# A change to a kernel

A Trainium2 kernel in Tile for eight cores. Each change is traced through the code before it is run; then its result is given, and at the end why.

## The inputs

From the reference program:

~~~python
D_MODEL = 1024
BATCH = 1
SEQ = 1024
DEPTH = 1
CHUNK = 128
SG_HEADS = 8
SG_WIDTH = D_MODEL
SG_HEAD_DIM = SG_WIDTH // SG_HEADS
CV_WIDTH = D_MODEL
CV_K = 31
FFN_DIM = 2816
FFN_K = 3
EPS = 1e-6
IN_COLS = 2 * SG_WIDTH + 2 * CV_WIDTH + 2 * D_MODEL
kernel_name = "hybrid_gmlp_conformer_convffn_encoder"
_drawn_inputs = setup_float32
def setup_float32(seed: int = 0) -> dict:
    key = jax.random.key(0)
    ks = jax.random.split(key, 20)
    f32 = jnp.float32
    L, D = DEPTH, D_MODEL
    def nrm(k, shape, scale):
        return jax.random.normal(k, shape, f32) * scale
    return {
        "x": jax.random.normal(ks[0], (BATCH, SEQ, D), f32),
        "norm1_g": 1.0 + nrm(ks[1], (L, D), 0.02),
        "w_in": nrm(ks[2], (L, D, IN_COLS), D ** -0.5),
        "sg_ln_g": 1.0 + nrm(ks[3], (L, SG_WIDTH), 0.02),
        "sg_ln_b": nrm(ks[4], (L, SG_WIDTH), 0.02),
        "sg_w": nrm(ks[5], (L, SG_HEADS, CHUNK, CHUNK), CHUNK ** -0.5),
        "sg_b": 1.0 + nrm(ks[6], (L, SG_HEADS, CHUNK), 0.1),
        "w_a_out": nrm(ks[7], (L, SG_WIDTH, D), SG_WIDTH ** -0.5),
        "cv_dw_w": nrm(ks[8], (L, CV_K, CV_WIDTH), CV_K ** -0.5),
        "cv_dw_b": nrm(ks[9], (L, CV_WIDTH), 0.02),
        "cv_ln_g": 1.0 + nrm(ks[10], (L, CV_WIDTH), 0.02),
        "cv_ln_b": nrm(ks[11], (L, CV_WIDTH), 0.02),
        "w_b_out": nrm(ks[12], (L, CV_WIDTH, D), CV_WIDTH ** -0.5),
        "w_o": nrm(ks[13], (L, D, D), D ** -0.5),
        "norm2_g": 1.0 + nrm(ks[14], (L, D), 0.02),
        "w_up": nrm(ks[15], (L, D, 2 * FFN_DIM), D ** -0.5),
        "ffn_dw_w": nrm(ks[16], (L, FFN_K, FFN_DIM), FFN_K ** -0.5),
        "ffn_dw_b": nrm(ks[17], (L, FFN_DIM), 0.02),
        "w_down": nrm(ks[18], (L, FFN_DIM, D), FFN_DIM ** -0.5),
        "final_g": 1.0 + nrm(ks[19], (D,), 0.02),
    }
def setup_float32(seed=0):
    import zlib
    import numpy as np
    out = dict(_drawn_inputs(seed))
    spreads = {}
    factors = {'norm1_g': 3.482,
     'sg_ln_g': 8.0,
     'sg_ln_b': 8.0,
     'cv_dw_b': 18.937,
     'cv_ln_g': 62.352,
     'cv_ln_b': 64.0,
     'norm2_g': 12.288,
     'ffn_dw_b': 16.894,
     'final_g': 8.047,
     'sg_b': 3.819}
    for name, (base, spread) in spreads.items():
        noise = np.random.default_rng([zlib.crc32(name.encode()), seed]).standard_normal(out[name].shape)
        drawn = base * np.exp(spread * noise) if base else spread * noise
        out[name] = __import__('jax').numpy.asarray(drawn.astype(out[name].dtype))
    for name, factor in factors.items():
        out[name] = (out[name] * factor).astype(out[name].dtype)
    return out
def setup_inputs():
    return {k: jnp.asarray(v).astype(jnp.bfloat16) for k, v in setup_float32(0).items()}
~~~

## The kernel

This version passes the check below. Lines that stand in the diff are not repeated here, as marked.

~~~python
from contextlib import ExitStack
import concourse.bass as bass
import concourse.tile as tile
from concourse import mybir
from concourse.masks import make_identity
BF = mybir.dt.bfloat16
F32 = mybir.dt.float32
ACT = mybir.ActivationFunctionType
OP = mybir.AluOpType
ALL = ("core_a", "core_b", "hbm")
GROUPS = [list(range(8))]
P = 128
EPS = 1e-6
MB = [128, 128, 96]
def input_shard_spec():
    return {
        "cv_dw_w": (None, None, ALL),
        "cv_dw_b": (None, ALL),
        "ffn_dw_w": (None, None, ALL),
        "ffn_dw_b": (None, ALL),
        "x": (None, ALL, None),
    }
def kernel(tc: tile.TileContext, ins: dict, outs: list) -> None:
    nc = tc.nc
    out = outs[0]
    V, A, G, PE, SP = nc.vector, nc.scalar, nc.gpsimd, nc.tensor, nc.sync
    pid = SP.partition_id()
    with ExitStack() as ctx:
# ... lines 29 to 36 stand in the diff
            return ov.tile(list(shape), dt, name=name, offset=int(kb * 1024))
# ... lines 38 to 71 stand in the diff
        SP.dma_start(out=sgw[:], in_=ins["sg_w"][0].rearrange("h i j -> i h j"))
        sgb = T([1, 1024], BF, "sgb")
        SP.dma_start(out=sgb[:], in_=ins["sg_b"][0].rearrange("h i -> (h i)").unsqueeze(0))
        gB, bB = O([P, 1024], BF, "gB", 22.5), O([P, 1024], BF, "bB", 24.5)
        SP.dma_start(out=gB[:], in_=ins["sg_ln_g"].broadcast_to([P, 1024]))
        SP.dma_start(out=bB[:], in_=ins["sg_ln_b"].broadcast_to([P, 1024]))
        cg, cb, g2 = (T([P, 8], BF, n) for n in ("cg", "cb", "g2"))
        for t, n in ((cg, "cv_ln_g"), (cb, "cv_ln_b"), (g2, "norm2_g")):
            SP.dma_start(out=t[:], in_=ins[n][0].rearrange("(k p) -> p k", p=P))
        wa, wb, wo = (T([P, 8, 1024], BF, n) for n in ("wa", "wb", "wo"))
        def load_rows(w, name):
            v = ins[name][0].rearrange("(r p) c -> p r c", p=P)
# ... lines 84 to 157 stand in the diff
                s = sems.pop()
                n = cc.remote_dma_broadcast_einops(dst, src, remote_sem=s, **kw)
                cc.wait_inc(s, n, acquire=[dst])
            def a2a(dst, src):
                send(dst, src, rearrange="R p S f -> S p R f")
            def ag(dst, src):
                send(dst, src, repeat="R p f -> S p R f")
            def rstd(ssq, n):
                t = rot.tile([P, 1], F32, name="rs_t")
                if n == 2:
                    G.tensor_scalar(t[:], ssq[:, 0:1], ssq[:, 1:2], EPS, OP.add, OP.add)
                else:
                    G.tensor_scalar(t[:], ssq[:, 0:1], EPS, None, OP.add)
# ... lines 171 to 210 stand in the diff
                    PE.matmul(
                        pm[:].rearrange("p (r t) -> p r t", r=4),
                        win_ag[:, k, gi, :],
                        nr[:, t * 4 : (t + 1) * 4, k, :],
# ... lines 215 to 235 stand in the diff
                    PE.matmul(pm[:], nr[:, c, k, :], w[:, k, :], start=(k == 0), stop=(k == 7))
# ... lines 237 to 243 stand in the diff
                pc = MM()
                for i in range(8):
                    for b in range(4):
                        PE.matmul(
                            pc[32 * b : 32 * b + 32, :],
                            cw[:, b * 8 + i, :],
                            X[:, b, i + t * 512 : i + t * 512 + 512],
                            start=(i == 0),
                            stop=(i == 7),
                            tile_position=(0, 32 * b),
                        )
                sl = slice(t * 4, t * 4 + 4)
                pv = pc[:].rearrange("p (s t) -> p s t", s=4)
                A.activation(csend[:, sl, :], pv, ACT.Identity, bias=cvb[:, 0:1])
# ... lines 258 to 265 stand in the diff
                PE.matmul(pstat[:, s, 1:2], csq[:, s, :], ones[:, 0:1], start=True, stop=True)
# ... lines 267 to 277 stand in the diff
                V.bn_stats(st[:, i, :], vr[:, 1024 + i * 512 : 1536 + i * 512])
            V.bn_aggr(mv[:], st[:])
            rv = rstd(mv[:, 1:2], 1)
            vn = T([P, 1024], BF, "vn")
# ... lines 282 to 287 stand in the diff
                for j in range(4):
                    h = i * 4 + j
                    o = pm[:, j * P : (j + 1) * P]
# ... lines 291 to 323 stand in the diff
            V.tensor_tensor(sm[:, 2:3], sm[:, 0:1], sm[:, 0:1], OP.mult)
# ... lines 325 to 339 stand in the diff
                V.tensor_tensor(cn[:, sl, :], cn[:, sl, :], rb[:, 1:2, :].to_broadcast([P, 4, P]), OP.subtract)
                for r in range(q * 4, q * 4 + 4):
                    A.activation(ct[:, r, :], cn[:, r, :], ACT.Tanh, bias=cbh[:, r : r + 1], scale=cgh[:, r : r + 1])
                    V.tensor_scalar(cy[:, r, :], cn[:, r, :], cgh[:, r : r + 1], cbh[:, r : r + 1], OP.mult, OP.add)
                for r in range(q * 4, q * 4 + 4, 2):
# ... lines 345 to 428 stand in the diff
                for i in range(2):
                    for r in range(8):
                        PE.matmul(
                            py[i][:],
                            arecv[b][:m, r, :],
                            wd[b][:m, r, i * 512 : (i + 1) * 512],
                            start=(b == 0 and r == 0),
                            stop=(b == 2 and r == 7),
                        )
# ... lines 438 to 450 stand in the diff
~~~

## The check

Each version is built for the chip and then run in the instruction-level simulator with its race detector on. The run must end, and the outputs must be finite and agree with the reference within bounds. A version can fail by a data race, a semaphore race, a deadlock, NaN or inf, wrong values, a read of memory that it has not written, or a refusal by the build. The simulator fills memory that was never written with NaN and refuses most reads of bytes that still belong to an earlier tile. Tile gives a tile its slot at its first write; tiles of one tag take their slots in the order in which the code first writes them, while other ready work may be reordered; a deadlock over slots is found when the kernel is built. The race detector takes semaphore waits and drains, with what follows from them, as order. Queue order serves between TensorE's matmuls and transposes, except in the row-tile case below; on another engine it does not order a compute instruction's write after an earlier compute instruction's read, whatever the distance. It also counts as data races, when nothing orders them, two engines on one PSUM bank and 32-partition quadrant, reads included; two matmuls from different row tiles of one tiling mode into one bank and quadrant; and two Pool instructions in which different Q7 cores both read or both write the same 16 partitions, the cores being counted from each operand's start partition. A wait on an engine's compute instruction covers its earlier compute instructions. Most reads of SBUF or PSUM bytes last written under another tensor's name are refused, padding included.

## Change 1, to the kernel above

~~~diff
--- before.py
+++ after.py
@@ -29,8 +29,8 @@
         sb = ctx.enter_context(tc.sbuf_pool(name="sb", bufs=1))
         ov = ctx.enter_context(tc.sbuf_pool(name="ov", bufs=1))
         rot = ctx.enter_context(tc.sbuf_pool(name="rot", bufs=2))
-        ps = ctx.enter_context(tc.psum_pool(name="ps", bufs=7))
-        pst = ctx.enter_context(tc.psum_pool(name="pst", bufs=1))
+        ps = ctx.enter_context(tc.psum_pool(name="ps", bufs=6))
+        pst = ctx.enter_context(tc.psum_pool(name="pst", bufs=2))
         def T(shape, dt, name):
             return sb.tile(list(shape), dt, name=name)
         def O(shape, dt, name, kb):
@@ -38,34 +38,37 @@
         def MM(shape=(P, 512)):
             return ps.tile(list(shape), F32, tag="mm", name="mm")
         def TP():
-            return pst.tile([P, 8, P], BF, tag="tp", name="tp")
+            return pst.tile([P, 4, P], BF, tag="tp", name="tp")
         nrecv = T([P, 8, 1024], BF, "nrecv")
         uvrecv = T([P, 8, 256], BF, "uvrecv")
         grecv = T([P, 8, 256], BF, "grecv")
         crecv = T([P, 8, P], BF, "crecv")
         srecv = T([P, 8, 2], F32, "srecv")
+        r1c = T([P, 8, 1], F32, "r1c")
+        rrow = T([1, 8, 2, P], BF, "rrow")
         arecv = [T([P, 8, P], BF, f"arecv{b}") for b in range(3)]
-        recvs = [nrecv, uvrecv, grecv, crecv, srecv, *arecv]
+        recvs = [nrecv, uvrecv, grecv, crecv, srecv, r1c, rrow, *arecv]
         w_in = ins["w_in"]
         xo = T([P, 1024], BF, "xo")
         for i in range(2):
             SP.dma_start(out=xo[:, i * 512 : (i + 1) * 512], in_=ins["x"][0, :, i * 512 : (i + 1) * 512])
         g1 = T([P, 8], BF, "g1")
-        A.dma_start(out=g1[:], in_=ins["norm1_g"][0].rearrange("(k p) -> p k", p=P))
+        SP.dma_start(out=g1[:], in_=ins["norm1_g"][0].rearrange("(k p) -> p k", p=P))
         win_ag = O([P, 8, 2, P], BF, "win_ag", 0)
         win_uv = O([P, 8, 256], BF, "win_uv", 4)
         win_gg = O([P, 8, 256], BF, "win_gg", 8)
         def wslice(c0, n, k0, k1):
             return w_in[0, k0 * P : k1 * P, bass.ds(pid * n + c0, n)].rearrange("(k p) c -> p k c", p=P)
-        for gi, c0 in ((1, 3072), (0, 2048)):
-            SP.dma_start(out=win_ag[:, :, gi, :], in_=wslice(c0, 128, 0, 8))
         for k0 in (0, 4):
-            SP.dma_start(out=win_uv[:, k0 : k0 + 4, :], in_=wslice(0, 256, k0, k0 + 4))
+            for gi, c0 in ((1, 3072), (0, 2048)):
+                SP.dma_start(out=win_ag[:, k0 : k0 + 4, gi, :], in_=wslice(c0, 128, k0, k0 + 4))
         taps = T([32, P], BF, "taps")
         G.memset(taps[:], 0.0)
         SP.dma_start(out=taps[0:31, :], in_=ins["cv_dw_w"][0])
         cvb = T([P, 1], BF, "cvb")
         SP.dma_start(out=cvb[:], in_=ins["cv_dw_b"].rearrange("o c -> c o"))
+        for k0 in (0, 4):
+            SP.dma_start(out=win_uv[:, k0 : k0 + 4, :], in_=wslice(0, 256, k0, k0 + 4))
         for k0 in (0, 4):
             SP.dma_start(out=win_gg[:, k0 : k0 + 4, :], in_=wslice(4096, 256, k0, k0 + 4))
         sgw = O([P, 8, P], BF, "sgw", 20.5)
@@ -84,74 +87,28 @@
             for r in range(8):
                 SP.dma_start(out=w[:, r, :], in_=v[:, r, :])
         load_rows(wa, "w_a_out")
-        load_rows(wb, "w_b_out")
-        load_rows(wo, "w_o")
-        wup = T([P, 8, 704], BF, "wup")
-        for k0 in range(0, 8, 2):
-            for i in range(2):
-                SP.dma_start(
-                    out=wup[:, k0 : k0 + 2, i * 352 : (i + 1) * 352],
-                    in_=ins["w_up"][0, k0 * P : (k0 + 2) * P, bass.ds(pid * 352 + i * 2816, 352)].rearrange(
-                        "(k p) c -> p k c", p=P
-                    ),
-                )
-        fw, fb = T([P, 3, 3], BF, "fw"), T([P, 3], BF, "fb")
-        for b in range(3):
-            m = MB[b]
-            SP.dma_start(out=fw[:m, b, :], in_=ins["ffn_dw_w"][0, :, b * P : b * P + m].rearrange("k c -> c k"))
-            SP.dma_start(out=fb[:m, b : b + 1], in_=ins["ffn_dw_b"][:, b * P : b * P + m].rearrange("o c -> c o"))
-        fg = T([P, 1024], BF, "fg")
-        SP.dma_start(out=fg[:], in_=ins["final_g"][:].unsqueeze(0).broadcast_to([P, 1024]))
-        wd = [T([P, 8, 1024], BF, "wd0"), wa, None]
-        wdv = ins["w_down"][0].rearrange("(r f) c -> f r c", r=8)
-        def load_wd(b):
-            for r in range(8):
-                SP.dma_start(out=wd[b][: MB[b], r, :], in_=wdv[b * P : b * P + MB[b], r, :])
-        load_wd(0)
+        warm = T([P, 512], BF, "warm")
+        V.memset(warm[:], 0.0)
+        wact = T([P, 1], F32, "wact")
+        V.memset(wact[:], 0.0)
+        A.activation(wact[:], wact[:], ACT.Gelu_apprx_tanh)
         ident = T([P, P], BF, "ident")
         make_identity(nc, ident[:])
+        mhalf = T([P, 1], F32, "mhalf")
+        G.memset(mhalf[:], -0.5)
+        ones = T([P, P], BF, "ones")
+        G.memset(ones[:], 1.0)
         identf = T([P, P], F32, "identf")
         V.tensor_copy(identf[:], ident[:])
-        ones = T([P, P], BF, "ones")
-        G.memset(ones[:], 1.0)
-        onesf = T([P, P], F32, "onesf")
-        G.memset(onesf[:], 1.0)
         hT = O([P, 1056], BF, "hT", 26.5)
         G.memset(hT[:, 0:15], 0.0)
         G.memset(hT[:, 1039:1056], 0.0)
-        e4 = T([P, 32], BF, "e4")
-        for j in range(4):
-            V.tensor_copy(e4[32 * j : 32 * j + 32, :], ident[32 * j : 32 * j + 32, 32 * j : 32 * j + 32])
-        wsc = MM((P, 4, 8))
-        for b in range(4):
-            for j in range(4):
-                PE.matmul(
-                    wsc[32 * j : 32 * j + 32, b, :],
-                    taps[:, 32 * b : 32 * b + 32],
-                    ident[0:32, 8 * j : 8 * j + 8],
-                    start=True,
-                    stop=True,
-                    tile_position=(0, 32 * j),
-                )
-        cw = T([P, 32, 32], BF, "cw")
-        V.scalar_tensor_tensor(
-            cw[:],
-            e4[:].unsqueeze(1).to_broadcast([P, 32, 32]),
-            0.5,
-            wsc[:].rearrange("p b i -> p (b i)").unsqueeze(2).to_broadcast([P, 32, 32]),
-            OP.mult,
-            OP.mult,
-        )
-        g1f, g2f = T([P, 8], F32, "g1f"), T([P, 8], F32, "g2f")
-        V.tensor_copy(g1f[:], g1[:])
-        G.tensor_copy(g2f[:], g2[:])
-        cgh, cbh = T([P, 8], F32, "cgh"), T([P, 8], F32, "cbh")
-        V.tensor_scalar(cgh[:], cg[:], 0.5, None, OP.mult)
-        V.tensor_scalar(cbh[:], cb[:], 0.5, None, OP.mult)
-        mhalf = T([P, 1], F32, "mhalf")
-        G.memset(mhalf[:], -0.5)
+        def warmup(n):
+            pm = MM()
+            for _ in range(n):
+                PE.matmul(pm[:], warm[:, 0:P], warm[:], start=True, stop=True)
         NAG = 4
-        nsems = 2 * NAG + 4 + 3 + 2
+        nsems = 2 * NAG + 3 + 4 + 3 + 2
         with tc.collective(replica_groups=GROUPS, shared_outs=[t[:] for t in recvs], sems=nsems) as cc:
             sems = list(cc.sems)
             def send(dst, src, **kw):
@@ -171,40 +128,83 @@
                 r = rot.tile([P, 1], F32, name="rs_r")
                 G.tensor_tensor(r[:], t[:], mhalf[:], OP.pow)
                 return r
-            def sumsq(src, dst, eng):
-                if eng is A:
-                    junk = rot.tile([P, 512], BF, name="junk")
-                    A.activation(junk[:], src, ACT.Square, scale=1.0 / 32, accum_out=dst)
-                else:
-                    junk = rot.tile([P, 512], BF, name="junkv")
-                    V.scalar_tensor_tensor(junk[:], src, 1.0 / 1024, src, OP.mult, OP.mult, accum_out=dst)
-            def norm_T_ag(src, ssq, g, nn, nsend):
-                r = rstd(ssq, 2)
-                V.tensor_scalar(nn[:, 0:512], src[:, 0:512], r[:], None, OP.mult)
-                A.activation(nn[:, 512:1024], src[:, 512:1024], ACT.Copy, scale=r[:])
+            def sumsq(src, dst):
+                junk = rot.tile([P, 512], BF, name="junk")
+                A.activation(junk[:], src, ACT.Square, scale=1.0 / 32, accum_out=dst)
+            nsend = T([P, 8, P], BF, "nsend")
+            nfl = nsend[:].rearrange("p a b -> p (a b)")
+            def transposes(src, h):
                 tp = TP()
-                for k in range(8):
-                    PE.transpose(tp[:, k, :], nn[:, k * P : (k + 1) * P], ident[:])
-                for q in range(NAG):
-                    for k in range(q * 8 // NAG, (q + 1) * 8 // NAG):
-                        if k % 2 == 0:
-                            V.tensor_scalar(nsend[:, k, :], tp[:, k, :], g[:, k : k + 1], None, OP.mult)
-                        else:
-                            A.activation(nsend[:, k, :], tp[:, k, :], ACT.Copy, scale=g[:, k : k + 1])
-                    sl = slice(q * 1024 // NAG, (q + 1) * 1024 // NAG)
-                    ag(nrecv[:, :, sl], nsend[:].rearrange("p a b -> p (a b)")[:, sl])
+                for k in range(4):
+                    PE.transpose(tp[:, k, :], src[:, (h * 4 + k) * P : (h * 4 + k + 1) * P], ident[:])
+                return tp
+            def send_T(src, g, h):
+                tp = transposes(src, h)
+                n = NAG // 2
+                w = 4 // n
+                for q in range(n):
+                    k0 = h * 4 + q * w
+                    V.tensor_tensor(
+                        nsend[:, k0 : k0 + w, :],
+                        tp[:, q * w : (q + 1) * w, :],
+                        g[:, k0 : k0 + w].unsqueeze(2).to_broadcast([P, w, P]),
+                        OP.mult,
+                    )
+                    sl = slice(k0 * P, (k0 + w) * P)
+                    ag(nrecv[:, :, sl], nfl[:, sl])
+            def send_row(r, dst):
+                pr = MM((1, P))
+                PE.matmul(pr[:], r[:], identf[:], start=True, stop=True)
+                rs = rot.tile([1, 2, P], BF, name="rs_row")
+                V.tensor_copy(rs[:, 0, :], pr[:])
+                V.tensor_tensor(rs[:, 1, :], pr[:], rs[:, 0, :], OP.subtract)
+                ag(dst[:].rearrange("o r a t -> o r (a t)"), rs[:].rearrange("o a t -> o (a t)"))
+            Rb = T([P, 1024], F32, "Rb")
+            def bcast_row(row):
+                for t in range(2):
+                    pr = MM()
+                    for a in range(2):
+                        PE.matmul(
+                            pr[:].rearrange("p (r t) -> p r t", r=4),
+                            ones[0:1, :],
+                            row[:, t * 4 : (t + 1) * 4, a, :],
+                            start=(a == 0),
+                            stop=(a == 1),
+                        )
+                    A.copy(Rb[:, t * 512 : (t + 1) * 512], pr[:])
             nr = nrecv[:].rearrange("p r (k t) -> p r k t", k=8)
+            warmup(6)
+            for h in range(2):
+                send_T(xo, g1, h)
             ss1 = T([P, 2], F32, "ss1")
-            sumsq(xo[:, 0:512], ss1[:, 0:1], V)
-            sumsq(xo[:, 512:1024], ss1[:, 1:2], A)
-            nn = T([P, 1024], BF, "nn")
-            nsend = T([P, 8, P], BF, "nsend")
-            norm_T_ag(xo, ss1, g1f, nn, nsend)
-            wsT = O([P, 8, P], BF, "wsT", 28.75)
-            tp = TP()
-            for h in range(8):
-                PE.transpose(tp[:, h, :], sgw[:, h, :], ident[:])
-            V.tensor_copy(wsT[:], tp[:])
+            for i in range(2):
+                sumsq(xo[:, i * 512 : (i + 1) * 512], ss1[:, i : i + 1])
+            r1 = rstd(ss1, 2)
+            send_row(r1, rrow)
+            ag(r1c[:], r1[:])
+            wsc = MM((P, 4, 8))
+            for b in range(4):
+                for j in range(4):
+                    PE.matmul(
+                        wsc[32 * j : 32 * j + 32, b, :],
+                        taps[:, 32 * b : 32 * b + 32],
+                        ident[0:32, 8 * j : 8 * j + 8],
+                        start=True,
+                        stop=True,
+                        tile_position=(0, 32 * j),
+                    )
+            e4 = T([P, 32], BF, "e4")
+            for j in range(4):
+                G.tensor_copy(e4[32 * j : 32 * j + 32, :], ident[32 * j : 32 * j + 32, 32 * j : 32 * j + 32])
+            cw = T([P, 32, 32], BF, "cw")
+            V.scalar_tensor_tensor(
+                cw[:],
+                e4[:].unsqueeze(1).to_broadcast([P, 32, 32]),
+                0.5,
+                wsc[:].rearrange("p b i -> p (b i)").unsqueeze(2).to_broadcast([P, 32, 32]),
+                OP.mult,
+                OP.mult,
+            )
             acc = {(gi, t): MM() for t in range(2) for gi in (1, 0)}
             for k in range(8):
                 for (gi, t), pm in acc.items():
@@ -215,21 +215,62 @@
                         start=(k == 0),
                         stop=(k == 7),
                     )
+                if k == 3:
+                    bcast_row(rrow)
             X = O([P, 4, 1032], BF, "X", 12)
             for t in range(2):
+                sl = slice(t * 512, (t + 1) * 512)
+                gr = rot.tile([P, 512], F32, name="f4", bufs=4)
+                V.tensor_tensor(gr[:], acc[1, t][:], Rb[:, sl], OP.mult)
+                ar = rot.tile([P, 512], F32, name="f4", bufs=4)
+                V.tensor_tensor(ar[:], acc[0, t][:], Rb[:, sl], OP.mult)
                 tg = rot.tile([P, 512], BF, name="tg")
-                A.activation(tg[:], acc[1, t][:], ACT.Tanh, scale=0.5)
+                A.activation(tg[:], gr[:], ACT.Tanh, scale=0.5)
                 V.scalar_tensor_tensor(
-                    hT[:, 15 + t * 512 : 15 + (t + 1) * 512], tg[:], 1.0, acc[0, t][:], OP.add, OP.mult
+                    hT[:, 15 + t * 512 : 15 + (t + 1) * 512], tg[:], 1.0, ar[:], OP.add, OP.mult
                 )
-            hv = hT[:]
             for j in range(4):
                 for b in range(4):
-                    eng = G if (j + b) % 2 else A
-                    eng.dma_start(
+                    SP.dma_start(
                         out=X[32 * j : 32 * j + 32, b, 0:1031],
                         in_=hT[32 * b : 32 * b + 32, 8 * j : 8 * j + 1031],
                     )
+            load_rows(wb, "w_b_out")
+            load_rows(wo, "w_o")
+            wup = T([P, 8, 704], BF, "wup")
+            for k0 in range(0, 8, 2):
+                for i in range(2):
+                    SP.dma_start(
+                        out=wup[:, k0 : k0 + 2, i * 352 : (i + 1) * 352],
+                        in_=ins["w_up"][0, k0 * P : (k0 + 2) * P, bass.ds(pid * 352 + i * 2816, 352)].rearrange(
+                            "(k p) c -> p k c", p=P
+                        ),
+                    )
+            fw, fb = T([P, 3, 3], BF, "fw"), T([P, 3], BF, "fb")
+            for b in range(3):
+                m = MB[b]
+                SP.dma_start(out=fw[:m, b, :], in_=ins["ffn_dw_w"][0, :, b * P : b * P + m].rearrange("k c -> c k"))
+                SP.dma_start(out=fb[:m, b : b + 1], in_=ins["ffn_dw_b"][:, b * P : b * P + m].rearrange("o c -> c o"))
+            fg = T([P, 1024], BF, "fg")
+            SP.dma_start(out=fg[:], in_=ins["final_g"][:].unsqueeze(0).broadcast_to([P, 1024]))
+            wd = [T([P, 8, 1024], BF, "wd0"), wa, None]
+            wdv = ins["w_down"][0].rearrange("(r f) c -> f r c", r=8)
+            def load_wd(b):
+                for r in range(8):
+                    SP.dma_start(out=wd[b][: MB[b], r, :], in_=wdv[b * P : b * P + MB[b], r, :])
+            load_wd(0)
+            wsT = O([P, 8, P], BF, "wsT", 28.75)
+            for h in range(2):
+                tp = TP()
+                for k in range(4):
+                    PE.transpose(tp[:, k, :], sgw[:, h * 4 + k, :], ident[:])
+                V.tensor_copy(wsT[:, h * 4 : h * 4 + 4, :], tp[:])
+            fwf, fbf = T([P, 3, 3], F32, "fwf"), T([P, 3], F32, "fbf")
+            cgh, cbh = T([P, 8], F32, "cgh"), T([P, 8], F32, "cbh")
+            V.tensor_scalar(cgh[:], cg[:], 0.5, None, OP.mult)
+            V.tensor_scalar(cbh[:], cb[:], 0.5, None, OP.mult)
+            r1h = T([P, 8], F32, "r1h")
+            V.tensor_scalar(r1h[:], r1c[:, :, 0], 0.5, None, OP.mult)
             def natural(w, c):
                 pm = MM((P, 256))
                 for k in range(8):
@@ -237,7 +278,7 @@
                 return pm
             uvsend = O([P, 8, 256], BF, "uvsend", 30.75)
             for c in range(8):
-                A.activation(uvsend[:, c, :], natural(win_uv, c)[:], ACT.Gelu_apprx_tanh)
+                A.activation(uvsend[:, c, :], natural(win_uv, c)[:], ACT.Gelu_apprx_tanh, scale=r1c[:, c, :])
             a2a(uvrecv[:], uvsend[:])
             csend, csq = T([P, 8, P], BF, "csend"), T([P, 8, P], BF, "csq")
             for t in range(2):
@@ -258,8 +299,9 @@
                 V.tensor_tensor(csq[:, sl, :], csend[:, sl, :], csend[:, sl, :], OP.mult)
             a2a(crecv[:], csend[:])
             gsend = T([P, 8, 256], BF, "gsend")
-            for c in range(4):
-                A.activation(gsend[:, c, :], natural(win_gg, c)[:], ACT.Tanh, scale=0.5)
+            def gate(c):
+                A.activation(gsend[:, c, :], natural(win_gg, c)[:], ACT.Tanh, scale=r1h[:, c : c + 1])
+            gate(0)
             pstat = MM((P, 8, 2))
             for s in range(8):
                 PE.matmul(pstat[:, s, 0:1], csend[:, s, :], ones[:, 0:1], start=True, stop=True)
@@ -267,11 +309,9 @@
             ssend = T([P, 8, 2], F32, "ssend")
             V.tensor_copy(ssend[:], pstat[:])
             a2a(srecv[:], ssend[:])
-            for c in range(4, 8):
-                A.activation(gsend[:, c, :], natural(win_gg, c)[:], ACT.Tanh, scale=0.5)
-            a2a(grecv[:], gsend[:])
-            wd[2] = O([P, 8, 1024], BF, "wd2", 0)
-            load_wd(2)
+            gate(1)
+            gate(2)
+            gate(3)
             st, mv = T([P, 2, 6], F32, "st"), T([P, 2], F32, "mv")
             vr = uvrecv[:].rearrange("p a b -> p (a b)")
             for i in range(2):
@@ -282,6 +322,8 @@
             V.tensor_scalar(vn[:], vr[:, 1024:2048], mv[:, 0:1], rv[:], OP.subtract, OP.mult)
             V.tensor_tensor(vn[:], vn[:], gB[:], OP.mult)
             V.tensor_tensor(vn[:], vn[:], bB[:], OP.add)
+            gate(4)
+            gate(5)
             sgu = T([P, 1024], BF, "sgu")
             for i in range(2):
                 pm = MM()
@@ -291,33 +333,6 @@
                     PE.matmul(o, wsT[:, h, :], vn[:, h * P : (h + 1) * P], start=True, stop=False)
                     PE.matmul(o, sgb[:, h * P : (h + 1) * P], ones[0:1, :], start=False, stop=True)
                 V.tensor_tensor(sgu[:, i * 512 : (i + 1) * 512], vr[:, i * 512 : (i + 1) * 512], pm[:], OP.mult)
-            def transpose8(src, dst):
-                tp = TP()
-                for r in range(8):
-                    PE.transpose(tp[:, r, :], src[:, r * P : (r + 1) * P], ident[:])
-                V.tensor_copy(dst[:, 0:4, :], tp[:, 0:4, :])
-                A.copy(dst[:, 4:8, :], tp[:, 4:8, :])
-            sguT = T([P, 8, P], BF, "sguT")
-            transpose8(sgu, sguT)
-            def rowmm(lhs, w):
-                res = []
-                for i in range(2):
-                    pm = MM()
-                    for r in range(8):
-                        PE.matmul(pm[:], lhs[:, r, :], w[:, r, i * 512 : (i + 1) * 512], start=(r == 0), stop=(r == 7))
-                    res.append(pm)
-                return res
-            m1 = O([P, 1024], F32, "m1", 20.5)
-            for i, pm in enumerate(rowmm(sguT, wa)):
-                V.scalar_tensor_tensor(
-                    m1[:, i * 512 : (i + 1) * 512].rearrange("p (r c) -> p r c", r=2),
-                    grecv[:, i * 2 : (i + 1) * 2, :],
-                    1.0,
-                    pm[:].rearrange("p (r c) -> p r c", r=2),
-                    OP.add,
-                    OP.mult,
-                )
-            load_wd(1)
             tot, sm = T([P, 2], F32, "tot"), T([P, 4], F32, "sm")
             V.tensor_reduce(tot[:], srecv[:].rearrange("p r f -> p f r"), mybir.AxisListType.X, OP.add)
             V.tensor_scalar(sm[:, 0:2], tot[:], 1.0 / 1024, None, OP.mult)
@@ -325,15 +340,46 @@
             V.tensor_tensor(sm[:, 3:4], sm[:, 1:2], sm[:, 2:3], OP.subtract)
             V.tensor_scalar(sm[:, 3:4], sm[:, 3:4], 0.0, None, OP.max)
             rc = rstd(sm[:, 3:4], 1)
+            gate(6)
+            gate(7)
+            a2a(grecv[:], gsend[:])
+            wd[2] = O([P, 8, 1024], BF, "wd2", 0)
+            load_wd(2)
+            def evac(tp, dst, h, eng=V):
+                if eng is A:
+                    A.copy(dst[:, h * 4 : h * 4 + 4, :], tp[:])
+                else:
+                    V.tensor_copy(dst[:, h * 4 : h * 4 + 4, :], tp[:])
+            sguT = T([P, 8, P], BF, "sguT")
+            for h in range(2):
+                evac(transposes(sgu, h), sguT, h, A)
             dgs = T([P, 2, P], F32, "dgs")
             V.tensor_scalar(dgs[:, 0, :], identf[:], rc[:], None, OP.mult)
             V.tensor_scalar(dgs[:, 1, :], dgs[:, 0, :], sm[:, 0:1], None, OP.mult)
+            onesf = T([P, P], F32, "onesf")
+            G.memset(onesf[:], 1.0)
             pb = MM((P, 2, P))
             PE.matmul(pb[:], onesf[:], dgs[:], start=True, stop=True)
             rb = T([P, 2, P], BF, "rb")
             V.tensor_copy(rb[:], pb[:])
+            def rowmm(lhs, w, i):
+                pm = MM()
+                for r in range(8):
+                    PE.matmul(pm[:], lhs[:, r, :], w[:, r, i * 512 : (i + 1) * 512], start=(r == 0), stop=(r == 7))
+                return pm
+            def gated(pm, i, first, dst):
+                V.scalar_tensor_tensor(
+                    dst.rearrange("p (r c) -> p r c", r=2),
+                    grecv[:, first + i * 2 : first + (i + 1) * 2, :],
+                    1.0,
+                    pm[:].rearrange("p (r c) -> p r c", r=2),
+                    OP.add,
+                    OP.mult,
+                )
+            pya = [rowmm(sguT, wa, i) for i in range(2)]
+            load_wd(1)
             cn, ct, cy = (O([P, 8, P], BF, n, kb) for n, kb in (("cn", 26.5), ("ct", 28.75), ("cy", 30.75)))
-            sT = T([P, 8, P], BF, "sT")
+            sT = csq
             for q in range(2):
                 sl = slice(q * 4, q * 4 + 4)
                 V.tensor_tensor(cn[:, sl, :], crecv[:, sl, :], rb[:, 0:1, :].to_broadcast([P, 4, P]), OP.mult)
@@ -345,84 +391,103 @@
                     V.scalar_tensor_tensor(
                         sT[:, r : r + 2, :], ct[:, r : r + 2, :], 1.0, cy[:, r : r + 2, :], OP.add, OP.mult
                     )
-            pms = [MM(), MM()]
-            for r in range(8):
-                for i in range(2):
+            m1 = O([P, 1024], F32, "m1", 20.5)
+            mg = vn
+            mT = sguT
+            for i in range(2):
+                gated(pya[i], i, 0, m1[:, i * 512 : (i + 1) * 512])
+            pyb = [rowmm(sT, wb, i) for i in range(2)]
+            pho = [MM(), MM()]
+            def wo_mm(i, h):
+                for r in range(h * 4, h * 4 + 4):
                     PE.matmul(
-                        pms[i][:], sT[:, r, :], wb[:, r, i * 512 : (i + 1) * 512], start=(r == 0), stop=(r == 7)
-                    )
-            mg = T([P, 1024], BF, "mg")
-            for i, pm in enumerate(pms):
+                        pho[i][:], mT[:, r, :], wo[:, r, i * 512 : (i + 1) * 512], start=(r == 0), stop=(r == 7)
+                    )
+            for i in range(2):
                 sl = slice(i * 512, (i + 1) * 512)
-                m2 = rot.tile([P, 512], F32, name="m2")
-                V.scalar_tensor_tensor(
-                    m2[:].rearrange("p (r c) -> p r c", r=2),
-                    grecv[:, 4 + i * 2 : 6 + i * 2, :],
-                    1.0,
-                    pm[:].rearrange("p (r c) -> p r c", r=2),
-                    OP.add,
+                m2 = rot.tile([P, 512], F32, name="f4", bufs=4)
+                gated(pyb[i], i, 4, m2[:])
+                V.tensor_tensor(mg[:, sl], m2[:], m1[:, sl], OP.add)
+                evac(transposes(mg, i), mT, i, A)
+                if i == 0:
+                    wo_mm(0, 0)
+                    wo_mm(1, 0)
+            hh = O([P, 1024], F32, "hh", 26.5)
+            hb = sgu
+            ss2 = T([P, 2], F32, "ss2")
+            wo_mm(0, 1)
+            wo_mm(1, 1)
+            for i in range(2):
+                sl = slice(i * 512, (i + 1) * 512)
+                V.scalar_tensor_tensor(hb[:, sl], pho[i][:], 0.5, xo[:, sl], OP.mult, OP.add)
+                send_T(hb, g2, i)
+                V.scalar_tensor_tensor(hh[:, sl], pho[i][:], 0.5, xo[:, sl], OP.mult, OP.add)
+                sumsq(hh[:, sl], ss2[:, i : i + 1])
+            r2 = rstd(ss2, 2)
+            r2k = T([P, 1], F32, "r2k")
+            G.tensor_copy(r2k[:], r2[:])
+            send_row(r2k, rrow)
+            V.tensor_copy(fwf[:], fw[:])
+            V.tensor_copy(fbf[:], fb[:])
+            def up(accs, c0, ks, hook=None):
+                for k in ks:
+                    for (b, t), pm in accs.items():
+                        m = MB[b]
+                        PE.matmul(
+                            pm[:m].rearrange("p (r t) -> p r t", r=4),
+                            wup[:, k, c0 + b * P : c0 + b * P + m],
+                            nr[:, t * 4 : (t + 1) * 4, k, :],
+                            start=(k == 0),
+                            stop=(k == 7),
+                        )
+            gT = [O([P, 1026], BF, f"gT{b}", 34.75 + 2.25 * b) for b in range(3)]
+            for b in range(3):
+                G.memset(gT[b][:, 0:1], 0.0)
+                G.memset(gT[b][:, 1025:1026], 0.0)
+            def gate_out(accs):
+                for (b, t), pm in accs.items():
+                    m = MB[b]
+                    sl = slice(t * 512, (t + 1) * 512)
+                    V.tensor_tensor(gT[b][:m, 1 + t * 512 : 1 + (t + 1) * 512], pm[:m], Rb[:m, sl], OP.mult)
+            g01 = {(b, t): MM() for b in range(2) for t in range(2)}
+            up(g01, 0, range(0, 6))
+            bcast_row(rrow)
+            up(g01, 0, range(6, 8))
+            gate_out(g01)
+            asends = [rot.tile([P, 8, P], BF, name="asend", bufs=3) for b in range(3)]
+            def conv_val(b, t):
+                m = MB[b]
+                o = t * 512
+                ac = rot.tile([P, 512], F32, name="f4", bufs=4)
+                A.activation(
+                    ac[:m],
+                    gT[b][:m, 1 + o : 513 + o],
+                    ACT.Identity,
+                    bias=fbf[:m, b : b + 1],
+                    scale=fwf[:m, b, 1:2],
+                )
+                V.scalar_tensor_tensor(ac[:m], gT[b][:m, o : 512 + o], fwf[:m, b, 0:1], ac[:m], OP.mult, OP.add)
+                V.scalar_tensor_tensor(ac[:m], gT[b][:m, 2 + o : 514 + o], fwf[:m, b, 2:3], ac[:m], OP.mult, OP.add)
+                ge = rot.tile([P, 512], BF, name="tg")
+                A.activation(ge[:m], ac[:m], ACT.Gelu_apprx_tanh)
+                pv = {(b, t): MM()}
+                up(pv, 352, range(8))
+                V.tensor_tensor(
+                    asends[b][:m, t * 4 : (t + 1) * 4, :],
+                    ge[:m].rearrange("p (s t) -> p s t", s=4),
+                    pv[b, t][:m].rearrange("p (s t) -> p s t", s=4),
                     OP.mult,
                 )
-                V.tensor_tensor(mg[:, sl], m2[:], m1[:, sl], OP.add)
-            mT = sguT
-            transpose8(mg, mT)
-            hh = O([P, 1024], F32, "hh", 26.5)
-            ss2 = T([P, 2], F32, "ss2")
-            for i, pm in enumerate(rowmm(mT, wo)):
-                sl = slice(i * 512, (i + 1) * 512)
-                V.scalar_tensor_tensor(hh[:, sl], pm[:], 0.5, xo[:, sl], OP.mult, OP.add)
-                sumsq(hh[:, sl], ss2[:, i : i + 1], A if i == 0 else V)
-            norm_T_ag(hh, ss2, g2f, nn, nsend)
-            def upmm(c0, m, t):
-                pm = MM()
-                for k in range(8):
-                    PE.matmul(
-                        pm[:m].rearrange("p (r t) -> p r t", r=4),
-                        wup[:, k, c0 : c0 + m],
-                        nr[:, t * 4 : (t + 1) * 4, k, :],
-                        start=(k == 0),
-                        stop=(k == 7),
-                    )
-                return pm
-            gacc = {(b, t): MM() for b in range(3) for t in range(2)}
-            for k in range(8):
-                for (b, t), pm in gacc.items():
-                    m = MB[b]
-                    PE.matmul(
-                        pm[:m].rearrange("p (r t) -> p r t", r=4),
-                        wup[:, k, b * P : b * P + m],
-                        nr[:, t * 4 : (t + 1) * 4, k, :],
-                        start=(k == 0),
-                        stop=(k == 7),
-                    )
-            gT = [O([P, 1026], BF, f"gT{b}", 34.75 + 2.25 * b) for b in range(3)]
-            for b in range(3):
-                m = MB[b]
-                G.memset(gT[b][:, 0:1], 0.0)
-                G.memset(gT[b][:, 1025:1026], 0.0)
+            conv_val(0, 0)
+            conv_val(0, 1)
+            a2a(arecv[0][:], asends[0][:])
+            g2t = {(2, t): MM() for t in range(2)}
+            up(g2t, 0, range(8))
+            gate_out(g2t)
+            for b in (1, 2):
                 for t in range(2):
-                    A.copy(gT[b][:m, 1 + t * 512 : 1 + (t + 1) * 512], gacc[b, t][:m])
-            for b in range(3):
-                m = MB[b]
-                asend = rot.tile([P, 8, P], BF, name="asend", bufs=3)
-                for t in range(2):
-                    ac = rot.tile([P, 512], F32, name="ac")
-                    o = t * 512
-                    V.tensor_scalar(
-                        ac[:m], gT[b][:m, 1 + o : 513 + o], fw[:m, b, 1:2], fb[:m, b : b + 1], OP.mult, OP.add
-                    )
-                    V.scalar_tensor_tensor(ac[:m], gT[b][:m, o : 512 + o], fw[:m, b, 0:1], ac[:m], OP.mult, OP.add)
-                    V.scalar_tensor_tensor(ac[:m], gT[b][:m, 2 + o : 514 + o], fw[:m, b, 2:3], ac[:m], OP.mult, OP.add)
-                    ge = rot.tile([P, 512], BF, name="ge")
-                    A.activation(ge[:m], ac[:m], ACT.Gelu_apprx_tanh)
-                    pv = upmm(352 + b * P, m, t)
-                    V.tensor_tensor(
-                        asend[:m, t * 4 : (t + 1) * 4, :],
-                        ge[:m].rearrange("p (s t) -> p s t", s=4),
-                        pv[:m].rearrange("p (s t) -> p s t", s=4),
-                        OP.mult,
-                    )
-                a2a(arecv[b][:m], asend[:m])
+                    conv_val(b, t)
+                a2a(arecv[b][: MB[b]], asends[b][: MB[b]])
             py = [MM(), MM()]
             for b in range(3):
                 m = MB[b]
@@ -438,13 +503,11 @@
             ss3 = T([P, 2], F32, "ss3")
             for i in range(2):
                 sl = slice(i * 512, (i + 1) * 512)
-                V.tensor_tensor(hh[:, sl], py[i][:], hh[:, sl], OP.add)
-                sumsq(hh[:, sl], ss3[:, i : i + 1], A if i == 0 else V)
+                V.scalar_tensor_tensor(hh[:, sl], py[i][:], r2k[:], hh[:, sl], OP.mult, OP.add)
+                sumsq(hh[:, sl], ss3[:, i : i + 1])
             r3 = rstd(ss3, 2)
-            osend = nsend
-            of = osend[:].rearrange("p a b -> p (a b)")
             for i in range(2):
                 sl = slice(i * 512, (i + 1) * 512)
-                V.scalar_tensor_tensor(of[:, sl], hh[:, sl], r3[:], fg[:, sl], OP.mult, OP.mult)
-                ag(nrecv[:, :, sl], of[:, sl])
+                V.scalar_tensor_tensor(nfl[:, sl], hh[:, sl], r3[:], fg[:, sl], OP.mult, OP.mult)
+                ag(nrecv[:, :, sl], nfl[:, sl])
                 SP.dma_start(out=out[0, :, sl].rearrange("(r p) d -> p r d", p=P), in_=nrecv[:, :, sl])
~~~

### Trace

1. The hunks, in order.
 - Pools: `ps` goes from 7 to 6 buffers, `pst` from 1 to 2. `TP` shrinks to `[P, 4, P]`.
 - New receive tiles `r1c` and `rrow` join `recvs`. The `win_ag`, `win_uv` and `g1` loads are reordered on SP.
 - The loads of `wb`, `wo`, `wup`, `fw`, `fb`, `fg` and `wd0` move after the X copies. `warm`, `wact` and `warmup` are new, and `nsems` changes.
 - `norm_T_ag` becomes `send_T`, `send_row`, `bcast_row` and `Rb`, so the norm factor is applied after the matmuls.
 - The 16 X copies all go to SP. `r1h`, `fwf` and `fbf` are new, and `wsT` is built in halves.
 - The `win_gg` work becomes `gate(c)`. `sT = csq`, `mg = vn`, `mT = sguT` and `hb = sgu` reuse tiles.
 - The second norm is deferred through `r2k`. The FFN becomes `up`, `gate_out` and `conv_val`, with tag `f4` at 4 buffers. The tail scales `py` by `r2k`.

2. PSUM space: each tile pads to a 2 KiB bank. 6 + 2 = 8 banks, which is exactly the PSUM size the Trainium skill's PSUM page gives.

3. Can tag `mm` deadlock with six slots?
 - First writes run: warm-up, `send_row`, `wsc`, four `acc`, then two `pr` in `bcast_row` at k = 3.
 - At k = 3, four `acc` banks are live and the two `pr` tiles need two more. The warm-up, row and `wsc` tiles release without needing `acc`.
 - Middle: `pya` 2, `pyb` 2 and `pho` 2 total six, and `gated` releases the earlier ones.
 - FFN: `g01` takes 4 and `bcast_row` 2. After `gate_out(g01)`, `pv` takes 1 and `g2t` 2, then `py` 2.
 - No trip needs a seventh live bank.

4. Semaphores. Sends: 4 for x, 1 `rrow`, 1 `r1c`, uv, c, s and g (4), 4 for `hb`, 1 `rrow`, 3 `arecv`, 2 final. The sum is 20. `nsems = 2 * NAG + 3 + 4 + 3 + 2` is 8 + 12 = 20, so each `sems.pop()` has an entry.

5. Can a peer overwrite `nrecv` or `rrow` while it is still read?
 - The second `send_T` needs `hb`, which needs `pho`, `mT`, `m1` and then `grecv` from all cores.
 - Each core sends `grecv` after `gate(7)`, whose matmuls follow `acc` and the first `bcast_row` on TensorE. So every first-phase read precedes the second write.
 - The final sends need `arecv[2]` from all cores, which comes after the last `up`. Closed.

6. Shapes of the row path.
 - `PE.matmul(pr[:], r[:], identf[:])` has lhsT [128, 1] and rhs [128, 128], giving [1, 128].
 - `rs[:, 0, :]` holds the bf16 head and `rs[:, 1, :]` the remainder, with one PSUM input per instruction.
 - `bcast_row` uses lhsT [1, 128] and rhs [1, 4, 128], giving 512 columns in one bank, with start at a = 0 and stop at a = 1.

7. Is the algebra preserved?
 - Norm 1: `acc * Rb` scales columns by token. `scale=r1c[:, c, :]` and `r1h` scale the natural layout by partition, which is the token.
 - Norm 2: the gate half takes `Rb`. The value half stays unscaled and is linear into `py`, whose rows are the core's own tokens, so `r2k` at the end supplies the factor. `r2k` is a separate `T` tile, so rotation of `rs_r` does not reach it.

8. Reused tiles. `csq` is last read by `pstat` before `sT` is written. `vn` and `sgu` are read before `mg` and `hb`, and `sguT` is read by `pya` before `mT`. These stay under one name, with Tile tracking the accesses. In `ov`, `m1` at 20.5 to 24.5 covers `sgw` and `gB`, both used up by `vn` and `wsT`. `hh` at 26.5 to 30.5 overlaps `cn` and `ct`, both consumed into `sT`.

9. Space in SBUF. Added: about 4 KiB `rrow`, 4 KiB `Rb`, 1 KiB `warm`, 1 KiB `rs_row` and small tiles. Removed: `nn`, `mg`, `sT`, `junkv` and `ge`, 2 KiB each. `f4` at 8 KiB replaces `m2` and `ac` at 4 KiB each. Growth is near zero.

10. Who writes each byte that the new converted copies read?
 - `fw` is `T([P, 3, 3], BF, "fw")`, with no memset after it. The loads are `out=fw[:m, b, :]` and `out=fb[:m, b : b + 1]` with `m = MB[b]`.
 - b = 0 writes partitions 0 to 127 of `fw[:, 0, :]`. b = 1 does the same for column 1. b = 2 has m = 96 and writes partitions 0 to 95 only.
 - So `fw[96:128, 2, :]`, three bf16 values on each of 32 partitions, and `fb[96:128, 2]` have no writer.
 - The old code read these tiles only as `fw[:m, b, ...]` and `fb[:m, b : b + 1]`, so it never reached those rows.

11. Does the new code read them? `V.tensor_copy(fwf[:], fw[:])` covers all 128 partitions and all nine columns. `V.tensor_copy(fbf[:], fb[:])` covers all 128 × 3. Both include the unwritten rows. Could another line have filled them? `T` is a plain `sb.tile`, and the diff shows both allocation and loads with only DMAs between, so nothing fills them. The only later uses are `fwf[:m, b, ...]` and `fbf[:m, b : b + 1]`, so the values would not spread. The copy itself is still a read of never-written memory, on every core and every schedule.

12. Other partial tiles. `asends[2]` is written and sent with `: MB[b]`. `gT[2]` has its edges memset over all partitions and its body used with `:m`. `Rb`, `r1c` and `warm` are fully written. `taps` has its memset. Column 1031 of `X` is not read, since the last slice ends at 7 + 512 + 512 = 1031.

13. Weighing: slots, semaphores, cross-core order and algebra close. The two whole-tile copies of `fw` and `fb` read 32 unwritten partitions of the third block, whatever the schedule. The forecast is that the run stops at such a copy as a read of memory never written. A report of the NaN fill met on the way is the less likely name for the same fault.

Verdict before the run: it reads memory that it has not written, or goes out of bounds (chance of passing: 6 in 100).

### Result

The version read memory that it had not written, or went out of bounds.

~~~text
concourse.bass_interp.WorkerFailure: Worker process crashed during simulation: 1 (exit code 1), 2 (exit code 1), 3 (exit code 1), 4 (exit code 1), 5 (exit code 1), 6 (exit code 1), 7 (exit code 1), 8 (exit code 1)
Worker 1 raised RuntimeError: Attempt to read data for sbuf tensor fw_362 (id: 58) accessed memory that's partially uninitialized
(The other workers' errors are in this exception's `raised`, and on stderr.)
~~~

## Trying a fix

Steps 10 and 11 found this fault. The message's `fw_362 (id: 58)` is the source of `V.tensor_copy(fwf[:], fw[:])`. All 8 workers crashed, but only worker 1's text is shown. The `fbf` copy has the same slip. Copying `:m` per block matches every load and later read.

~~~diff
--- before.py
+++ after.py
@@ -428,6 +428,8 @@
             G.tensor_copy(r2k[:], r2[:])
             send_row(r2k, rrow)
-            V.tensor_copy(fwf[:], fw[:])
-            V.tensor_copy(fbf[:], fb[:])
+            for b in range(3):
+                m = MB[b]
+                V.tensor_copy(fwf[:m, b, :], fw[:m, b, :])
+                V.tensor_copy(fbf[:m, b : b + 1], fb[:m, b : b + 1])
             def up(accs, c0, ks, hook=None):
                 for k in ks:
~~~

Each copy now reads exactly the rows its DMA wrote, and `conv_val` reads only those rows of `fwf` and `fbf`. The patch adds four small Vector instructions and no tile, semaphore or byte of space. The remaining risk is a fault in the second half that the stop hid, such as a race on the second use of `nrecv` or `rrow`, or a value out of bounds. The counts and orders in steps 3 to 8 make that unlikely. Chance of passing: 83 in 100.

The patched version passed the check.

The run confirms that copying only the loaded rows cures the fault, and that the check finds no other fault behind the two copies; the patched version was not run on a chip. The message names only `fw`. The two copies were patched together, so the pass does not show by itself that the `fb` copy would have been refused. The patch gives up two whole-tile copies for six per-block ones and keeps the rest of the change, with no wait or fill added for the unwritten rows.

## Why change 1 failed

The deciding rule is the stated check: a copy's read of SBUF bytes the run has not written is refused, whether or not the values are used later. Before the change, every read of these tiles was sliced with `:m`, and that slicing protected them.

By the code, a chip would copy leftover bytes into rows of `fwf` and `fbf` that nothing reads, so only the checker objects; not run on a chip.

The trace in hindsight. The forecast before the first run was right, and steps 10 and 11 decided it. The gap in `fb` follows from the code, and the patched version closes both.

Step 9's "2 KiB each" holds for its list of removed tiles: `junkv` and `ge` are `[P, 512]` BF, 1 KiB per buffer, and `rot` has `bufs=2`; the value named `ge` now takes tag `tg`. Its "about 4 KiB `rrow`" holds: 8 × 2 × 128 × 2 bytes. The space doubt is settled, since simulation began.

Step 4's sum holds: 4 + 2 + 4 + 4 + 1 + 3 + 2 = 20.

Step 3's deadlock doubt is settled too, since a deadlock over slots is found when the kernel is built, and the build went through. Step 1 is wrong on one load: the `g1` load is not reordered on SP; its line keeps its place and moves from `A.dma_start` to `SP.dma_start`. Nothing in the failure turns on it. The doubts on order and values in steps 5 to 8 are settled by the patched version's pass, as it differs only in the copies into `fwf` and `fbf`.

To carry over. When a change adds a copy or conversion of a tile, check that every byte it reads has a writer, even if later reads are sliced. In a tile loaded in blocks of unequal height, look first at the rows that the shorter blocks leave out.
